# A change to a kernel

A Trainium2 kernel in raw Bass. Each change is traced through the code before it is run; then its result is given, and at the end why.

## The inputs

From the reference program:

~~~python
D_MODEL = 1024
BATCH = 1
SEQ = 512
DEPTH = 2
GRID_W = 64
CTX_LEN = 256
HEAD_DIM = 64
ATTN_DIM = D_MODEL // 2
N_Q_HEADS = ATTN_DIM // HEAD_DIM
N_KV_HEADS = N_Q_HEADS // 4
Q_PER_KV = N_Q_HEADS // N_KV_HEADS
KV_DIM = N_KV_HEADS * HEAD_DIM
GMLP_DIM = D_MODEL - ATTN_DIM
GMLP_GROUP_DIM = 128
N_GMLP_GROUPS = GMLP_DIM // GMLP_GROUP_DIM
CHUNK = 128
MIX_DIM = ATTN_DIM + GMLP_DIM
IN_DIM = ATTN_DIM + 2 * KV_DIM + 2 * GMLP_DIM
FF_DIM = 4 * D_MODEL
Q_BLOCK = 128
ROPE_THETA = 10000.0
EPS = 1e-6
N_MOD = 6
D_MIX = 1024
MLA_HEADS = 6
MLA_Q_RANK = 256
MLA_KV_RANK = 128
MLA_NOPE = 64
MLA_ROPE = 32
MLA_V = 64
POOL_WINDOWS = (2, 4, 8, 16)
POOL_GROUP = 64
POOL_WIDTH = POOL_GROUP * len(POOL_WINDOWS)
FOX_HEADS = 6
FOX_HEAD_DIM = 64
FOX_GATE_BIAS_INIT = 2.0
BLOCK_Q = 128
D_FF = 2816
IN_Q_A = MLA_Q_RANK
IN_KV_A = MLA_KV_RANK
IN_K_ROPE = MLA_ROPE
IN_POOL = POOL_WIDTH
IN_FOX_QKV = 3 * FOX_HEADS * FOX_HEAD_DIM
IN_FOX_F = FOX_HEADS
_drawn_inputs = setup_inputs
def setup_inputs(seed=0):
    out = dict(first_inputs(seed))
    for name, value in second_inputs(seed + 1).items():
        if name != "x":
            out[name + "_2"] = value
    return out
def setup_inputs(seed=0):
    import zlib
    import numpy as np
    out = dict(_drawn_inputs(seed))
    spreads = {}
    factors = {'ctx': 3.222,
     'norm1_g': 4.04,
     'q_norm_g': 8.0,
     'k_norm_g': 8.0,
     'gmlp_norm_g': 6.942,
     'b_spatial': 7.113,
     'norm2_g': 2.79,
     'ffn1_norm_2': 8.0,
     'mix_norm_2': 7.382,
     'q_a_norm_2': 8.0,
     'kv_a_norm_2': 21.626,
     'pool_scale_2': 8.0,
     'ffn2_norm_2': 8.0,
     'final_norm_2': 7.877}
    for name, (base, spread) in spreads.items():
        noise = np.random.default_rng([zlib.crc32(name.encode()), seed]).standard_normal(out[name].shape)
        drawn = base * np.exp(spread * noise) if base else spread * noise
        out[name] = __import__('jax').numpy.asarray(drawn.astype(out[name].dtype))
    for name, factor in factors.items():
        out[name] = (out[name] * factor).astype(out[name].dtype)
    return out
~~~

## The kernel

This version passes the check below. Parts that the changes do not touch are left out, as marked.

~~~python
import math
import numpy as np
import concourse.bass as bass
from concourse import mybir
F32 = mybir.dt.float32
F32R = mybir.dt.float32r
ALU = mybir.AluOpType
ACT = mybir.ActivationFunctionType
AX = mybir.AxisListType
P = 128
D = 1024
KD = D // P
T = 512
C = 256
TT = T // P
CT = C // P
EPS = 1e-6
L = 2
# ... lines 19 to 79 left out
def build_program(nc, a, out):
    from contextlib import ExitStack
    ctx = ExitStack()
    with ctx:
        slab = ctx.enter_context(nc.sbuf_tensor("slab", [P, 53120], F32))
        at = [nc.sbuf_base - 53120 * 4]
# ... lines 86 to 150 left out
        ps = ctx.enter_context(nc.psum_tensor("ps", [P, 8 * BANK], F32))
        ident = konst[:, K_IDENT:K_IDENT + P]
        def bank(b, n=BANK):
            return ps[:, b * BANK:b * BANK + n]
# ... lines 155 to 163 left out
        W = {"lat": T, "ctx": C}
        names = ("w_hi w_lo chunk_done z_taken gate_taken up_taken silu_ready relu_ready t_ready mid_hi mid_lo r_taken "
                 "sq_done sq_part sq_last rs_col rs_diag rs_cast sumsq sum_ready root_ready rstd_ready norm_t h_hi h_lo "
                 "warm_zero mod_used mod_taken mod_turned mod_added fd_free macc msum madd ws_turned ws_copied g_turned g_var g_root g_rs g_hat g_mixed gm_s gm_t gm_hi gm_lo "
                 "k_ms k_root k_rs k_n q_ms q_sum q_root q_rs q_rot q_fin k_his k_los q_his q_los v_turned v_copied "
# ... lines 169 to 173 left out
        dma_names = ("w_loaded0 w_loaded1 mod_loaded0 mod_loaded1 mod_loaded2 mod_loaded3 fd_loaded0 fd_loaded1 fd_loaded2 "
                     "ctx_loaded konst_loaded rows_loaded "
                     "x_loaded rope_loaded ws_loaded rf_loaded mla_loaded bd_loaded stored").split()
        S = {n: ctx.enter_context(nc.semaphore(n)) for n in names + dma_names}
# ... lines 178 to 182 left out
        for n in ("z_taken", "r_taken", "t_ready", "relu_ready", "mid_lo"):
# ... lines 184 to 194 left out
            def __getattr__(self, n):
                return self.spec[n]
            def at(self, name, k):
                return self.base[name] + k
        def add_norm(sets, a_col, b_col, to_h=True, block2=False):
            compact = to_h and any(s.chunks for s in stages)
            n = 1 if compact else len(sets)
            counts = dict(rs_col=1, rs_diag=sum(W[s] // P for s in sets), rs_cast=len(sets)) if compact else dict(rstd_ready=n)
            Stage("norm", dict(counts, sum_ready=1, root_ready=n, norm_t=KD * len(sets), h_hi=KD * len(sets),
                               h_lo=KD * len(sets)), sets=sets, a_col=a_col, b_col=b_col, to_h=to_h, block2=block2, compact=compact)
        def col(r):
            return lambda s, m: pc[:, r + m:r + m + 1]
        def no_shift(s, m):
            return zero_col[:, 0:1]
        Stage("setup", {})
        Stage("mod", {})
        for l in range(L):
            both = ("lat", "ctx")
            more = both if l < L - 1 else ("lat",)
            def a_col(i, l=l):
                return lambda s, m: gains[:, l, i, 0 if s == "lat" else 1, m:m + 1]
            def b_col(i, l=l):
                return lambda s, m: modv[:, l, 24 * i + m, (0 if s == "lat" else 1):(1 if s == "lat" else 2)]
            def gate(i, l=l):
# ... lines 219 to 225 stand in the diff
            for s in more[::-1]:
                nq = W[s] // P
                keys = C + T if s == "lat" else C
                U = 8 * nq
                groups = U * (2 if keys > BANK else 1)
                n_prep = 6 if s == "lat" else 8
                Stage("attention", dict(s_ready=U, s_max=U, p_exp=U, p_inv=U, p_norm=U, p_turned=groups, q_his=n_prep, q_los=n_prep,
                                        pt_act=groups // 2, pt_dve=groups // 2, pv_done=U // 2,
                                        ao_hi=4, ao_lo=4, gm_hi=4 * len(more) * (s == "lat"), gm_lo=4 * len(more) * (s == "lat")),
                      first=True, s=s, l=l, nq=nq, heads=8, qk=heads_qk, ahead=ahead, leads=s != "lat", last_keys=s == more[-1],
                      gm=[(s2, g) for s2 in more for g in range(4)] if s == "lat" else [])
                ahead = stages[-1]
            Stage("linear_r", dict(r_taken=8, sumsq=1, sq_part=1, sq_last=len(more)), 8, src="w_out", l=l, sets=more, gate=gate(0), group=None,
                  final=True, kt=KD, prep=None, block2=False)
            add_norm(more, a_col(1), b_col(1))
            for g in range(FF1_GROUPS):
                Stage("linear_sqrelu", dict(relu_ready=8, t_ready=8, mid_hi=8, mid_lo=8), 8, l=l, sets=more, group=g)
                last = g == FF1_GROUPS - 1
                ends = last and l == L - 1
                split_sq = len(more) * (last and not ends)
                Stage("linear_r", dict(r_taken=8, sumsq=1 * last, norm_t=8 * ends, h_hi=8 * ends, h_lo=8 * ends,
                                       sq_part=int(split_sq > 0), sq_last=split_sq), 8,
                      src="w_ff2", l=l, sets=more, gate=gate(1), group=g, final=last, kt=KD,
                      prep=(R_F1, hh_lat, hl_lat) if ends else None, block2=ends)
        lat = ("lat",)
        for l in range(L):
# ... lines 252 to 255 left out
            for part in ("ffn1", "mix", "ffn2"):
                if part == "mix":
                    Stage("linear_z2", dict(z_taken=16, sum_ready=1, root_ready=1, rstd_ready=1), 16, l=l, sets=lat)
# ... lines 259 to 264 left out
                    U = 12 * TT
                    Stage("attention", dict(s_ready=U, s_max=U, p_exp=U, p_inv=U, p_norm=U, p_turned=U, q_his=20, q_los=20, sel_done=6, o_zero=4, c_rows=4, c_lo=4, pt_act=U,
                                            pv_done=U // 2, ao_hi=6, ao_lo=6),
                          first=False, s="lat", l=l, nq=TT, heads=12, mixer=mixer, z2=z2, ahead=None, leads=False)
# ... lines 269 to 288 left out
        Stage("finish", dict(sum_ready=1, root_ready=1, rs_col=1, y_turned=1, y_copied=TT, y_scaled=TT))
# ... lines 290 to 317 left out
        for st in stages:
# ... lines 319 to 327 left out
        def feeds(st):
            return id(st) in feed_ends
# ... lines 330 to 355 left out
        mod_rows = scr[:, 10240:12288]
        def mod_cols(l, b):
            return modv[:, l, 4 * b:4 * b + 4, :]
        Z1_TILES = (4, 5, 10, 11, 12, 13, 0, 1, 2, 3, 6, 7, 8, 9)
        ws_raw = scr[:, 7424:7936].rearrange("p (g q) -> p g q", g=4)
        ws_t = scr[:, 7936:8448].rearrange("p (g q) -> p g q", g=4)
        ws_bias = scr[:, 8448:8960].rearrange("p (g q) -> p g q", g=4)
        k_rs = {"lat": scr[:, 5888:6400], "ctx": scr[:, 6400:6656]}
        def squares(t, s):
            if t == 2:
                return zt(4, s)
            if t == 3:
                return scr[:, 7424:7936] if s == "lat" else zt(5, s)
            if s == "lat":
                return scr[:, 9472:9984] if t == 1 else scr[:, 8960:9472]
            return scr[:, 256:512] if t == 1 else scr[:, 0:256]
        def z1_taken(t):
            return Z1_TILES.index(t) + 1
        def among_units(st, u):
            if not (st.first and st.last_keys):
                return None
            return ({1: "sums", 2: "biases", 3: "k0", 4: "hi", 5: "k1", 6: "rotate", 7: "turn", 8: "lo"} if st.l == 0 else
                    {1: "turn", 4: "k0", 6: "k1", 7: "hi", 9: "lo"}).get(u)
        def g_bank(g, s):
# ... lines 380 to 388 stand in the diff
        def q_scale(st, u):
            hd, qt = unit(st, u)
            t = qt + (TT if st.s == "ctx" else 0)
            return rq[:, t, hd:hd + 1]
        k_all = scr[:, 5120:5888]
        v_all = scr[:, 6656:7424].rearrange("p (t f) -> p t f", t=6)
        wq_b = scr[:, 0:1536].rearrange("p (k h m) -> p k h m", k=2, h=MLA_H)
        wkv_b = scr[:, 11392:12160].rearrange("p (a h f) -> p a h f", a=2, h=MLA_H)
        mla_kt = [scr[:, 1920 + 512 * i:2432 + 512 * i] for i in range(6)]
        mla_qt = [scr[:, 4992 + 512 * i:5504 + 512 * i] for i in range(6)]
        mla_sq = [scr[:, 8064 + 512 * i:8576 + 512 * i] for i in range(3)]
        mla_rs = [scr[:, 9600 + 512 * i:10112 + 512 * i] for i in range(2)]
        mla_tb = z[:, 10240:10752]
        pool_bd = scr[:, 11136:11392].rearrange("p (j m) -> p j m", j=2)
        ctx_hi, ctx_lo = ctx_scr[:, 0:2048], ctx_scr[:, 2048:4096]
        pool_a = ctx_lo[:, 0:1024].rearrange("p (j t) -> p j t", j=2)
        pool_b = ctx_lo[:, 1024:2048].rearrange("p (j t) -> p j t", j=2)
        fox_t = [ctx_hi[0:FOX_H, 512 * i:512 * i + 512] for i in range(4)]
        v_mla = z[:, 16 * T:16 * T + 4 * 384].rearrange("p (t f) -> p t f", t=4)
        x_free = x_ctx[:].rearrange("p k t -> p (k t)")
        def att_p(st, u, n):
            if st.first:
                p0 = (7424, 8192, 3584, 4352)[u % 4]
                return scr[:, p0:p0 + n]
            return (scr[:, 8064:8576], scr[:, 8576:9088], x_free[:, 512:1024], x_free[:, 1024:1536], x_free[:, 1536:2048])[u % 5][:, 0:n]
        def att_pt(st, u, c0, c1):
            p0 = (8960 + 768 * (u % 4)) if st.first else 9088 + 512 * (u % 4)
            return scr[:, p0 + c0:p0 + c1]
# ... lines 417 to 472 left out
        def steps(st, more):
            return range(units_of(st) + (0 if st.leads else more))
# ... lines 475 to 577 left out
        with nc.Block() as block:
            @block.sync
            def _(sp):
# ... lines 581 to 613 left out
                for st in stages:
                    if st.kind == "setup":
# ... lines 616 to 619 left out
                        for t in range(TT):
                            sp.dma_start(z[:, t * D:(t + 1) * D], a["x"][0, t * P:(t + 1) * P, :]).then_inc(S["x_loaded"], 16)
                        mod_load(0)
                        for t in range(CT):
                            sp.dma_start(z[:, (TT + t) * D:(TT + t + 1) * D], a["ctx"][0, t * P:(t + 1) * P, :]
# ... lines 625 to 632 left out
                    elif st.kind == "linear_z":
# ... lines 634 to 637 left out
                        for c in range(2 if st.l == 0 else 0, st.chunks):
                            load_chunk(st, c, c % 2, KD, w[:, :, Z1_TILES[c] * P:(Z1_TILES[c] + 1) * P])
                            if c == 3:
                                if st.chunk0:
                                    sp.wait_ge(S["chunk_done"], st.chunk0)
                                sp.dma_start(ws_raw[:, :, :], a["w_spatial"][st.l].rearrange("g p q -> p g q")
                                             ).then_inc(S["ws_loaded"], 16)
                                for g in range(4):
                                    sp.dma_start(ws_bias[:, g, :], a["b_spatial"][st.l, g:g + 1, :].to_broadcast([P, P])
                                                 ).then_inc(S["ws_loaded"], 16)
                            if feeds(st):
                                load_pieces(st, c - 2)
                    elif st.kind == "linear_z2":
# ... lines 651 to 654 left out
                        for c in range(16):
# ... lines 656 to 679 left out
                            else:
                                t = Z2_TILES[c]
                                c0 = 128 * t if t < 3 else 416 + 128 * (t - 3)
                                load_chunk(st, c, c % 2, KD, w[:, :, c0:c0 + P])
                    elif st.kind == "linear_r":
# ... lines 685 to 687 left out
                        if feeds(st):
# ... lines 689 to 691 left out
                    elif st.kind == "linear_sqrelu":
                        w = rows_of(a["w_ff1"][st.l], 0, KD)
                        if feeds(st):
# ... lines 695 to 703 left out
                    elif st.kind == "finish":
                        for t in range(TT):
# ... lines 706 to 709 left out
                        sp.wait_ge(S["stored"], 16 * TT)
            @block.tensor
            def _(pe):
# ... lines 713 to 804 left out
                def column_sums(n, b):
                    pe.wait_ge(S["macc"], n + 1)
                    l, blk = feed_blocks[n]
                    for m in range(4):
                        for c in range(conds_of(l, blk)):
                            mm = nc.tensor.matmul(bank(b)[:, 2 * m + c:2 * m + c + 1], feed_acc(n, c)[:, m * P:(m + 1) * P],
                                                  one_col[:], start=True, stop=True)
                    mm.then_inc(S["msum"], 1)
# ... lines 813 to 821 left out
                def sums_of(st, banks, name):
                    if feeds(st):
                        pe.wait_ge(S[name], st.at(name, 7))
                        for n, b in zip(feed_ends[id(st)], banks):
                            if turned_sums(n):
                                turn_sums(st, n, name)
                            else:
                                column_sums(n, b)
# ... lines 830 to 836 left out
                def beside_units(st, u):
                    z2, mx = st.z2, st.mixer
                    c, part = chunk_of(u), u % PART
                    if c < len(Z2_TILES):
                        if part == 0:
                            pe.wait_ge(S["w_lo"], z2.chunk0 + c + 1)
                            pe.wait_ge(S["z_taken"], z2.at("z_taken", max(c, Z2_AHEAD - 1) if c > Z2_AHEAD else Z2_AHEAD - 1))
# ... lines 844 to 847 left out
                    if u == 1:
                        pe.wait_ge(S["z_taken"], z2.at("z_taken", Z2_AHEAD))
# ... lines 850 to 869 left out
                    if u in (19, 22, 25):
# ... lines 871 to 875 left out
                        for t in range(TT):
# ... lines 877 to 883 left out
                def rotate(i):
                    nc.tensor.matmul(bank(7), konst[:, K_ROT64:K_ROT64 + P], zt(i), start=True, stop=True
                                     ).then_inc(S["q_rot"], 1)
# ... lines 887 to 898 left out
                for st in stages:
                    if st.kind == "setup":
# ... lines 901 to 904 left out
                        def turn_x(i0, i1):
                            for i in range(i0, i1):
# ... lines 907 to 913 left out
                        pe.wait_ge(S["x_loaded"], 16 * TT)
                        turn_x(0, 2 * TT)
# ... lines 916 to 919 left out
                    elif st.kind == "mod":
# ... lines 921 to 938 left out
                        turn_x(2 * TT, 2 * (TT + CT))
                        block(1)
                        pe.wait_ge(S["x_copied"], 2 * (TT + CT))
# ... lines 942 to 954 left out
                    elif st.kind == "norm":
# ... lines 956 to 962 left out
                        if not feeds(linear[[x.chunk0 for x in linear].index(st.chunk0) - 1]):
# ... lines 964 to 971 left out
                            pe.wait_ge(S["rs_diag"], st.at("rs_diag", i + 1))
                            mm = nc.tensor.matmul(rs_home(st, s)[:, t * P:(t + 1) * P], konst[:, K_AVG_D:K_AVG_D + P],
                                                  rs_diag[s][:, t * P:(t + 1) * P], start=True, stop=True)
                            if t == W[s] // P - 1:
                                mm.then_inc(S["rs_cast"], 1)
                        idle_products(2)
                    elif st.kind == "linear_z":
                        def free(c, s):
                            pe.wait_ge(S["z_taken"], c + (st.at("z_taken", 0) + s - 1))
                        def chunk(c, name):
                            hi, lo = h[name]
                            def before(k):
                                n = KD * (name == "ctx") + k + 1
                                pe.wait_ge(S["h_lo"], st.at("h_lo", n - 2 * KD))
                            return products(bank(up_banks[name] + c % 2, W[name]), c % 2, KD, hi, lo, W[name],
                                            before if c == 0 else None)
                        def g_turn(j):
                            for i, s, t in g_tiles(j, st.more):
                                mm = nc.tensor.transpose(g_bank(i, s)[:, t * P:(t + 1) * P], zt(10 + i, s)[:, t * P:(t + 1) * P], ident)
                            mm.then_inc(S["g_turned"], 1)
                        def g_mix(j):
                            pe.wait_ge(S["g_hat"], st.at("g_hat", j + 1))
                            for i, s, t in g_tiles(j, st.more):
# ... lines 995 to 1005 stand in the diff
                        for c in range(2):
                            pe.wait_ge(S["w_lo"], st.chunk0 + c + 1)
                            free(c, 0)
                        product_pair([bank(c, T) for c in range(2)], KD, hh_lat, hl_lat, T,
                                     lambda k: pe.wait_ge(S["h_lo"], st.at("h_lo", k + 1 - 2 * KD)))
                        for c, name in [(0, "ctx"), (1, "ctx")] + [(c, s) for c in range(2, 14) for s in st.more]:
                            if name == "lat":
                                pe.wait_ge(S["w_lo"], st.chunk0 + c + 1)
                                free(c, 0)
                            mm = chunk(c, name)
                            if name != (st.sets if c < 2 else st.more)[-1]:
                                continue
                            mm.then_inc(S["chunk_done"], 1)
                            if c == 2:
                                pe.wait_ge(S["z_taken"], st.at("z_taken", 2))
                                for s, b in (("lat", 2), ("ctx", 3)):
                                    mm = nc.tensor.matmul(bank(b, W[s]), konst[:, K_AVG64:K_AVG64 + P], squares(4, s),
                                                          start=True, stop=True)
                                mm.then_inc(S["k_ms"], 1)
                                for s, b in (("lat", 6), ("ctx", 7)):
                                    for t in range(W[s] // P):
                                        mm = nc.tensor.transpose(bank(b)[:, t * P:(t + 1) * P], zt(5, s)[:, t * P:(t + 1) * P], ident)
                                mm.then_inc(S["v_turned"], 1)
                            if c == 4:
                                pe.wait_ge(S["k_root"], st.at("k_root", 1))
                                pe.wait_ge(S["v_copied"], st.at("v_copied", 1))
                                pe.wait_ge(S["ws_loaded"], st.at("ws_loaded", 80))
                                for g in range(4):
                                    mm = nc.tensor.transpose(bank(2)[:, g * P:(g + 1) * P], ws_raw[:, g, :], ident)
                                mm.then_inc(S["ws_turned"], 1)
                                if feeds(st):
                                    column_sums(0, 7)
                            if c == 5:
                                pe.wait_ge(S["ws_copied"], st.at("ws_copied", 1))
                                g_turn(0)
                            if c == 6:
                                if feeds(st):
# ... lines 1043 to 1072 stand in the diff
                                pe.wait_ge(S["q_fin"], st.at("q_fin", 3))
                                rotate(2)
                        if not feeds(st):
                            pe.wait_ge(S["q_fin"], st.at("q_fin", 4))
                            rotate(3)
                    elif st.kind == "linear_z2":
                        mx = st.mixer
                        def h_ready(k):
                            pe.wait_ge(S["h_lo"], st.at("h_lo", k + 1 - KD))
                        for c in range(Z2_AHEAD):
                            pe.wait_ge(S["w_lo"], st.chunk0 + c + 1)
                            pe.wait_ge(S["z_taken"], st.at("z_taken", c - 1))
                            products(bank(c % 2), c % 2, KD, hh_lat, hl_lat, T, h_ready if c == 0 else None
                                     ).then_inc(S["chunk_done"], 1)
                            if c == 0:
                                norm_sum(st, {"lat": 4})
                            if c == 2:
                                pe.wait_ge(S["mla_sq"], mx.at("mla_sq", 1))
                                nc.tensor.matmul(bank(5), konst[:, K_AVG128:K_AVG128 + P], mla_sq[0], start=True, stop=True
                                                 ).then_inc(S["mla_ms"], 1)
                            if c == 3:
                                pe.wait_ge(S["mla_sq"], mx.at("mla_sq", 3))
                                for k in range(2):
                                    mm = nc.tensor.matmul(bank(4), konst[:, K_AVG256:K_AVG256 + P], mla_sq[1 + k],
# ... lines 1097 to 1129 left out
                    elif st.kind == "linear_r":
# ... lines 1131 to 1158 left out
                        elif tail(st):
                            run_linear(st, taken, down_banks, mid2, inputs="mid_lo", splits=[(0, 2, st.sets)])
                            for c in (2, 4, 6):
                                run_linear(st, taken, down_banks, mid2, splits=[(c, c + 2, st.sets)])
                                if c == 4:
                                    turn_y(st, range(4), range(TT))
# ... lines 1165 to 1174 left out
                    elif st.kind == "attention":
                        if st.first:
                            pe.wait_ge(S["z_taken"], st.at("z_taken", -1))
                            pe.wait_ge(S["gm_s"], st.at("gm_s", 0))
# ... lines 1179 to 1183 left out
                        def scores(u):
# ... lines 1185 to 1188 left out
                            if not st.first and u in (S_WIDE, S_WIDE + 1):
                                pe.wait_ge(S["z_taken"], st.z2.at("z_taken", len(Z2_TILES)))
                            dst = s_slot(st, u, n)
                            if st.first and u == 1:
                                pe.wait_ge(S["z_taken"], st.at("z_taken", 0))
                            if st.first:
# ... lines 1195 to 1198 left out
                                for c0 in range(0, n, BANK):
                                    c1 = min(n, c0 + BANK)
                                    nc.tensor.matmul(dst[:, c0:c1], q, k_hi[:, hd // 4, c0:c1], start=True, stop=False)
                                    mm = nc.tensor.matmul(dst[:, c0:c1], q, k_lo[hd // 4][:, c0:c1], start=False, stop=True)
# ... lines 1203 to 1234 left out
                        def values(st, v):
# ... lines 1236 to 1243 left out
                            if st.first and pair == 1 and qt == 0:
                                pe.wait_ge(S["q_fin"], st.qk.at("q_fin", 5))
# ... lines 1246 to 1253 left out
                            for kt in range(nk):
                                for r in range(2):
# ... lines 1256 to 1259 left out
                                    else:
                                        c0 = kt * P + 64 * r
                                        val = zt(11 + (hd - MLA_H) // 2)[:, c0:c0 + 64]
# ... lines 1263 to 1266 left out
                        for u in steps(st, lag(st) + 2):
                            if u < U:
                                scores(u)
                                if among_units(st, u) == "sums":
                                    pe.wait_ge(S["q_fin"], st.qk.at("q_fin", 4))
                                    column_sums(3, 7)
# ... lines 1273 to 1283 left out
                    elif st.kind == "finish":
                        pe.wait_ge(S["sumsq"], st.at("sumsq", 0))
                        for t in range(TT):
# ... lines 1287 to 1292 left out
            def _(act):
# ... lines 1294 to 1319 left out
                def prepare(qk, s, hd):
                    if s == "lat":
                        act.wait_ge(S["q_fin"], qk.at("q_fin", 2 + hd // 2))
                    else:
                        act.wait_ge(S["z_taken"], qk.at("z_taken", z1_taken(hd // 2)))
# ... lines 1325 to 1363 left out
                def prepare2(st, hd):
# ... lines 1365 to 1373 left out
                    else:
                        act.wait_ge(S["z_taken"], st.z2.at("z_taken", 12 + 2 * ((hd - MLA_H) // 2) - 1))
# ... lines 1376 to 1387 left out
                for st in stages:
                    if st.kind == "setup":
# ... lines 1390 to 1413 left out
                        def take_x(i0, i1):
                            for i in range(i0, i1):
                                act.wait_ge(S["x_turned"], i + 1)
                                t, k0 = i // 2, 4 * (i % 2)
                                dst = x_lat[:, k0:k0 + 4, t * P:(t + 1) * P] if t < TT else \
                                    x_ctx[:, k0:k0 + 4, (t - TT) * P:(t - TT + 1) * P]
# ... lines 1420 to 1423 left out
                        take_x(0, 2 * TT)
# ... lines 1425 to 1441 left out
                        act.wait_ge(S["x_copied"], 2 * TT)
                        square_x("lat", 0)
                        take_x(2 * TT, 2 * (TT + CT))
                        act.wait_ge(S["x_copied"], 2 * (TT + CT))
# ... lines 1446 to 1463 left out
                    elif st.kind == "linear_z2":
                        deferred_root(st)
                        mx = st.mixer
                        for c in range(Z2_AHEAD):
                            if c == 1:
                                act.wait_ge(S["rf_loaded"], mx.at("rf_loaded", 48))
                            if 1 <= c <= 3:
                                act.wait_ge(S["z_taken"], st.at("z_taken", c))
# ... lines 1472 to 1494 left out
                    elif st.kind == "linear_z":
                        up_banks = {"lat": 0, "ctx": 4}
                        def hat(j):
                            act.wait_ge(S["g_rs"], st.at("g_rs", j + 1))
                            for n, (g, s, t) in enumerate(g_tiles(j, st.more)):
                                o = nc.scalar.activation(zt(10 + g, s)[:, t * P:(t + 1) * P], g_bank(g, s)[:, t * P:(t + 1) * P],
                                                         ACT.Identity, bias=gmu[:, n, :], scale=grs[:, n, :])
                            o.then_inc(S["g_hat"], 1)
                        def g_root(j):
                            n = len(g_tiles(j, st.more))
                            act.wait_ge(S["g_var"], st.at("g_var", j + 1))
                            nc.scalar.activation(grs[:, 0:n, :], grs[:, 0:n, :], ACT.Sqrt).then_inc(S["g_root"], 1)
                        for c in range(st.chunks):
                            if c < 13:
                                split(st.chunk0 + c + 2, c % 2, KD if c < 12 else next_kt(st))
                            if c == 3:
                                act.wait_ge(S["k_ms"], st.at("k_ms", 1))
                                root(k_rs["lat"], bank(2))
                                root(k_rs["ctx"], bank(3, C)).then_inc(S["k_root"], 1)
                                act.wait_ge(S["v_turned"], st.at("v_turned", 1))
                                nc.scalar.activation(v_all[:, 2:6, :].rearrange("p t f -> p (t f)"), bank(6), ACT.Copy)
                                nc.scalar.activation(v_all[:, 0:2, :].rearrange("p t f -> p (t f)"), bank(7, C), ACT.Copy
                                                     ).then_inc(S["v_copied"], 1)
# ... lines 1518 to 1524 stand in the diff
                            sets = st.sets if c < 2 else st.more
                            for name in sets:
                                b = bank(up_banks[name] + c % 2, W[name])
                                if t < 4:
                                    o = nc.scalar.activation(zt(t, name), b, ACT.Identity, scale=pc[:, R_QK + st.l:R_QK + st.l + 1])
                                else:
                                    o = nc.scalar.activation(zt(t, name), b, ACT.Gelu_apprx_tanh if t >= 6 else ACT.Copy)
                            if t <= 4:
                                if t == 2:
                                    act.wait_ge(S["q_fin"], st.at("q_fin", 1))
                                for name in sets:
                                    o = nc.scalar.activation(squares(t, name), bank(up_banks[name] + c % 2, W[name]), ACT.Square)
                            o.then_inc(S["z_taken"], 1)
                            if c == 4:
                                act.wait_ge(S["ws_turned"], st.at("ws_turned", 1))
                                nc.scalar.activation(ws_t.rearrange("p g q -> p (g q)"), bank(2), ACT.Copy
                                                     ).then_inc(S["ws_copied"], 1)
                            if c in (7, 11):
                                hat((c - 7) // 4)
                            if c in (8, 9):
                                kv = c - 8
                                act.wait_ge(S["q_fin"], st.at("q_fin", 1))
                                for half in range(2):
                                    hi_copy(k_hi[64 * half:64 * half + 64, kv, :], k_all[64 * kv:64 * kv + 64, :]
                                            ).then_inc(S["k_his"], 1)
                            if c == 12:
                                if feeds(st):
                                    act.wait_ge(S["fd_free"], 16)
                                for hd in range(2):
                                    prepare(st, "ctx" if "ctx" in st.more else "lat", hd)
# ... lines 1555 to 1613 left out
                    elif st.kind == "attention":
# ... lines 1615 to 1626 left out
                        for u in steps(st, lag(st) + 3):
# ... lines 1628 to 1645 left out
                            if st.first and u >= 3 and u % 2 and u // 2 <= len(st.gm):
                                s2, g = st.gm[u // 2 - 1]
                                act.wait_ge(S["gm_t"], st.qk.at("gm_t", g + 1))
# ... lines 1649 to 1660 left out
                    elif st.kind == "finish":
                        use_table(ACT.Sqrt)
                        act.wait_ge(S["sum_ready"], st.at("sum_ready", 1))
                        root(rs_col[:, 0:TT], bank(y_bank(3, 1))[:, Y_SUMS:Y_SUMS + TT]).then_inc(S["root_ready"], 1)
                        act.wait_ge(S["rs_col"], st.at("rs_col", 1))
                        act.wait_ge(S["y_turned"], st.at("y_turned", 0))
                        for t in range(TT):
# ... lines 1668 to 1670 left out
            def _(dve):
# ... lines 1672 to 1763 left out
                def take_z2(z2, c):
                    dve.wait_ge(S["chunk_done"], z2.chunk0 + c + 1)
                    t = Z2_TILES[c]
                    if 5 <= t < 8:
                        nc.vector.scalar_tensor_tensor(zt(t), bank(c % 2 if c < Z2_AHEAD else 0), HD ** -0.5, rstd2, ALU.mult,
                                                       ALU.mult).then_inc(S["z_taken"], 1)
                    else:
                        nc.vector.tensor_tensor(zt(t), bank(c % 2 if c < Z2_AHEAD else 0), rstd2, ALU.mult
                                                ).then_inc(S["z_taken"], 1)
                def ahead_of_unit(st, u):
                    c = chunk_ends(u)
                    if c is not None:
                        take_z2(st.z2, c)
                        if c == len(Z2_TILES) - 1:
                            nc.vector.memset(marks[:, 0:1], 0.0).then_inc(S["z_taken"], 1)
# ... lines 1779 to 1801 left out
                def turn(qk, i, n, dst):
                    dve.wait_ge(S["q_rot"], qk.at("q_rot", n + 1))
                    if n:
                        dve.wait_ge(S["q_fin"], qk.at("q_fin", n))
# ... lines 1806 to 1808 left out
                    nc.vector.tensor_tensor(dst, zt(i), tmp, ALU.add).then_inc(S["q_fin"], 1)
# ... lines 1810 to 1815 left out
                for st in stages:
# ... lines 1817 to 1901 left out
                    elif st.kind == "linear_z":
                        add_biases()
                        def g_stats(j, first, last):
                            tiles = g_tiles(j, st.more)
# ... lines 1906 to 1909 left out
                            for n in range(first, last):
                                o = nc.vector.bn_aggr(mv[:, n, :], stats[:, n, :])
                            link(o)
                            if last == len(tiles):
                                nc.vector.tensor_scalar(grs[:, 0:last, :], mv[:, 0:last, 1:2], EPS, None, ALU.add
                                                        ).then_inc(S["g_var"], 1)
                        def g_rstd(j):
                            n = len(g_tiles(j, st.more))
                            dve.wait_ge(S["g_root"], st.at("g_root", j + 1))
                            link(nc.vector.reciprocal(grs[:, 0:n, :], grs[:, 0:n, :]))
                            nc.vector.scalar_tensor_tensor(gmu[:, 0:n, :], mv[:, 0:n, 0:1], -1.0, grs[:, 0:n, :], ALU.mult, ALU.mult
                                                           ).then_inc(S["g_rs"], 1)
                        def scaled(j):
                            dve.wait_ge(S["g_mixed"], st.at("g_mixed", j + 1))
                            for g in (2 * j, 2 * j + 1):
                                for s in st.more:
                                    nt = W[s] // P
                                    o = nc.vector.scalar_tensor_tensor(
                                        zt(10 + g, s).rearrange("p (t c) -> p t c", t=nt),
                                        g_bank(g, s).rearrange("p (t c) -> p t c", t=nt),
                                        pc[:, R_GM + 4 * st.l + g:R_GM + 4 * st.l + g + 1],
                                        ws_bias[:, g:g + 1, :].to_broadcast([P, nt, P]), ALU.mult, ALU.add)
                            o.then_inc(S["gm_s"], 1)
                        def modulation_done(n, b):
# ... lines 1934 to 1939 stand in the diff
                            if c < 13:
                                split(st.chunk0 + c + 2, c % 2, KD if c < 12 else next_kt(st))
                            if c == 4:
                                dve.wait_ge(S["k_root"], st.at("k_root", 1))
                                nc.vector.reciprocal(k_rs["lat"], k_rs["lat"])
                                nc.vector.reciprocal(k_rs["ctx"], k_rs["ctx"]).then_inc(S["k_rs"], 1)
                                dve.wait_ge(S["k_rs"], st.at("k_rs", 1))
                                gk = pc[:, R_QK + 2 + st.l:R_QK + 3 + st.l]
                                nc.vector.scalar_tensor_tensor(zt(4), zt(4), gk, k_rs["lat"], ALU.mult, ALU.mult
                                                               ).then_inc(S["k_n"], 1)
                                nc.vector.scalar_tensor_tensor(k_part("ctx"), zt(4, "ctx"), gk, k_rs["ctx"], ALU.mult, ALU.mult
                                                               ).then_inc(S["k_n"], 1)
                                modulation_done(0, 7)
                            if c == 5:
                                dve.wait_ge(S["rope_loaded"], 16)
                                dve.wait_ge(S["g_turned"], st.at("g_turned", 1))
                                g_stats(0, 0, half)
                            if c == 6:
                                g_stats(0, half, 2 * half)
# ... lines 1959 to 1978 stand in the diff
                                dve.wait_ge(S["q_root"], st.at("q_root", 1))
                                x = q_scales(st.more, 0, 4)
                                nc.vector.reciprocal(x, x).then_inc(S["q_rs"], 1)
                            if c == 12:
                                scaled(1)
                                turn(st, 2, 3, zt(2))
                                for hd in range(2):
                                    prepare(st.at("q_his", hd + 1), "ctx" if "ctx" in st.more else "lat", hd)
                    elif st.kind == "linear_z2":
                        deferred_rstd(st)
                        mx = st.mixer
                        u2 = z[:, 3 * T:5 * T].rearrange("p (j t) -> p j t", j=2)
                        ft = zt(15)[0:FOX_H, :]
                        def normed(k, r, rs):
                            nc.vector.scalar_tensor_tensor(zt(k), zt(k), pc[:, r:r + 1], rs, ALU.mult, ALU.mult
                                                           ).then_inc(S["mla_n"], 1)
                        for c in range(Z2_AHEAD):
                            if c == 4:
                                dve.wait_ge(S["mla_root"], mx.at("mla_root", 2))
                                link(nc.vector.reciprocal(mla_rs[0], mla_rs[0]))
                            if c == 5:
                                link(nc.vector.reciprocal(mla_rs[1], mla_rs[1]))
                                normed(2, R_KVA + st.l, mla_rs[1])
                            if c == 6:
                                rope_query(mx, 0)
                                rope_query(mx, 1)
                            if c == 7:
                                dve.wait_ge(S["z_taken"], st.at("z_taken", 4))
# ... lines 2007 to 2033 left out
                    elif st.kind == "linear_r":
                        add_biases()
                        def pair(c, nkt):
                            for s in range(2):
                                if feeds(st):
# ... lines 2039 to 2066 left out
                        if feeds(st):
# ... lines 2068 to 2072 left out
                    elif st.kind == "linear_sqrelu":
                        add_biases()
                        def pair(c, nkt):
                            for s in range(2):
                                if feeds(st):
# ... lines 2078 to 2090 left out
                        if feeds(st):
# ... lines 2092 to 2117 left out
                    elif st.kind == "attention":
# ... lines 2119 to 2131 left out
                        for u in steps(st, lag(st) + 3):
                            if not st.first:
                                ahead_of_unit(st, u)
                            if u < U:
# ... lines 2136 to 2139 left out
                                if st.first:
                                    if u == 0:
                                        dve.wait_ge(S["q_rs"], st.at("q_rs", 0))
# ... lines 2143 to 2181 left out
                    elif st.kind == "finish":
                        dve.wait_ge(S["root_ready"], st.at("root_ready", 1))
                        nc.vector.reciprocal(rs_col[:, 0:TT], rs_col[:, 0:TT]).then_inc(S["rs_col"], 1)
                        dve.wait_ge(S["rs_col"], st.at("rs_col", 1))
                        for t in range(TT):
                            dve.wait_ge(S["y_turned"], st.at("y_turned", int(t == TT - 1)))
# ... lines 2188 to 2190 left out
            def _(pool):
# ... lines 2192 to 2207 left out
                nc.gpsimd.memset(marks[:, 3:4], 0.0).then_inc(S["z_taken"], 2)
# ... lines 2209 to 2212 left out
                for st in stages:
# ... lines 2214 to 2224 left out
                    elif st.kind == "linear_z":
                        for g in range(4):
                            pool.wait_ge(S["gm_s"], st.at("gm_s", 1 + g // 2))
                            pool.wait_ge(S["z_taken"], st.at("z_taken", z1_taken(6 + g)))
                            for s in st.more:
                                o = nc.gpsimd.tensor_tensor(zt(6 + g, s), zt(10 + g, s), zt(6 + g, s), ALU.mult)
                            o.then_inc(S["gm_t"], 1)
# ... lines 2232 to 2249 left out
                    elif st.kind == "linear_z2":
# ... lines 2251 to 2256 left out
                        pool.wait_ge(S["z_taken"], st.at("z_taken", 6))
# ... lines 2258 to 2285 left out
~~~

## The check

Each version is built for the chip and then run in the instruction-level simulator with its race detector on. The run must end, and the outputs must be finite and agree with the reference within bounds. A version can fail by a data race, a semaphore race, a deadlock, NaN or inf, wrong values, a read of memory that it has not written, or a refusal by the build. The simulator fills memory that was never written with NaN and refuses most reads of bytes that still belong to an earlier tile.

## Change 1, to the kernel above

~~~diff
--- before.py
+++ after.py
@@ -219,7 +219,7 @@
                 return lambda s, m: modv[:, l, bass.ds(24 * i + 16 + m, 1), 0 if s == "lat" else 1]
             add_norm(both, a_col(0), b_col(0))
             Stage("linear_z", dict(z_taken=14, ws_turned=1, ws_copied=1, g_turned=2, g_var=2, g_root=2, g_rs=2, g_hat=2, g_mixed=2,
-                                   gm_s=2, gm_t=4, ws_loaded=80, k_ms=1, k_root=1, k_rs=1, k_n=2, q_ms=1, q_sum=1, q_root=1, q_rs=1, q_rot=5, q_fin=5,
+                                   gm_s=2, gm_t=4, ws_loaded=80, k_ms=1, k_root=1, k_rs=1, k_n=2, q_ms=3, q_sum=3, q_root=1, q_rs=1, q_rot=5, q_fin=5,
                                    k_his=4, k_los=4, q_his=2, q_los=2, v_turned=1, v_copied=1), 14, w="w_in", l=l, sets=both, more=more)
             heads_qk = stages[-1]
             ahead = None
@@ -380,9 +380,10 @@
             return bank((2, 6)[g % 2]) if s == "lat" else ps[:, 3 * BANK + C * (g % 2):3 * BANK + C * (g % 2) + C]
         def g_tiles(j, sets):
             return [(2 * j + i, s, t) for i in range(2) for s in sets for t in range(W[s] // P)]
+        Q_SUMS = 64
         def q_sums(b, sets, i0, i1):
             nt = TT + CT * ("ctx" in sets)
-            return bank(b)[:, 0:8 * nt].rearrange("p (t h) -> p t h", h=8)[:, :, 2 * i0:2 * i1]
+            return bank(b)[:, Q_SUMS:Q_SUMS + 8 * nt].rearrange("p (t h) -> p t h", h=8)[:, :, 2 * i0:2 * i1]
         def q_scales(sets, i0, i1):
             nt = TT + CT * ("ctx" in sets)
             return rq[:, 0:nt, 2 * i0:2 * i1]
@@ -995,11 +996,12 @@
                                 mm = nc.tensor.matmul(g_bank(i, s)[:, t * P:(t + 1) * P], zt(10 + i, s)[:, t * P:(t + 1) * P],
                                                       ws_t[:, i, :], start=True, stop=True)
                             mm.then_inc(S["g_mixed"], 1)
-                        def q_squares():
+                        def q_squares(i0, i1):
+                            pe.wait_ge(S["z_taken"], st.at("z_taken", z1_taken(i1 - 1)))
                             for s in st.more:
                                 for t in range(W[s] // P):
-                                    for i in range(4):
-                                        c0 = 8 * (t + TT * (s == "ctx")) + 2 * i
+                                    for i in range(i0, i1):
+                                        c0 = Q_SUMS + 8 * (t + TT * (s == "ctx")) + 2 * i
                                         mm = nc.tensor.matmul(bank(7)[:, c0:c0 + 2], squares(i, s)[:, t * P:(t + 1) * P],
                                                               konst[:, K_AVG64:K_AVG64 + P:HD], start=True, stop=True)
                             mm.then_inc(S["q_ms"], 1)
@@ -1043,30 +1045,31 @@
                                     pe.wait_ge(S["madd"], 2)
                                 pe.wait_ge(S["k_n"], st.at("k_n", 2))
                                 rotate(4)
-                            if c == 7 and feeds(st):
+                            if c == 7:
                                 pe.wait_ge(S["q_fin"], st.at("q_fin", 1))
-                                column_sums(1, 7)
+                                if feeds(st):
+                                    column_sums(1, 7)
+                                q_squares(0, 1)
                             if c == 8:
                                 g_mix(0)
                                 if feeds(st):
                                     pe.wait_ge(S["madd"], 3)
-                                pe.wait_ge(S["q_fin"], st.at("q_fin", 1))
-                                pe.wait_ge(S["z_taken"], st.at("z_taken", z1_taken(0)))
+                                pe.wait_ge(S["q_sum"], st.at("q_sum", 1))
                                 rotate(0)
                             if c == 9:
                                 pe.wait_ge(S["gm_s"], st.at("gm_s", 1))
                                 g_turn(1)
+                                pe.wait_ge(S["q_fin"], st.at("q_fin", 2))
                                 if feeds(st):
-                                    pe.wait_ge(S["q_fin"], st.at("q_fin", 2))
                                     column_sums(2, 7)
+                                q_squares(1, 2)
                             if c == 10:
                                 if feeds(st):
                                     pe.wait_ge(S["madd"], 4)
-                                pe.wait_ge(S["q_fin"], st.at("q_fin", 2))
-                                pe.wait_ge(S["z_taken"], st.at("z_taken", z1_taken(3)))
-                                q_squares()
+                                pe.wait_ge(S["q_sum"], st.at("q_sum", 2))
+                                q_squares(2, 4)
                             if c == 11:
-                                pe.wait_ge(S["q_sum"], st.at("q_sum", 1))
+                                pe.wait_ge(S["q_sum"], st.at("q_sum", 3))
                                 rotate(1)
                             if c == 12:
                                 g_mix(1)
@@ -1518,7 +1521,7 @@
                             if c in (7, 11):
                                 g_root((c - 7) // 4)
                             if c == 11:
-                                act.wait_ge(S["q_sum"], st.at("q_sum", 1))
+                                act.wait_ge(S["q_sum"], st.at("q_sum", 3))
                                 root(q_scales(st.more, 0, 4), q_scales(st.more, 0, 4)).then_inc(S["q_root"], 1)
                             act.wait_ge(S["chunk_done"], st.chunk0 + c + 1)
                             t = Z1_TILES[c]
@@ -1934,6 +1937,9 @@
                             if feeds(st):
                                 due.append((feed_ends[id(st)][n], b))
                                 add_biases()
+                        def take_sums(n, i0, i1):
+                            dve.wait_ge(S["q_ms"], st.at("q_ms", n))
+                            nc.vector.tensor_copy(q_scales(st.more, i0, i1), q_sums(7, st.more, i0, i1)).then_inc(S["q_sum"], 1)
                         half = len(g_tiles(0, st.more)) // 2
                         for c in range(st.chunks):
                             add_pieces(st, c)
@@ -1959,20 +1965,21 @@
                                 turn(st, 4, 0, k_part("lat"))
                             if c == 7:
                                 g_rstd(0)
+                                take_sums(1, 0, 1)
                                 modulation_done(1, 7)
                             if c == 8:
                                 dve.wait_ge(S["ws_loaded"], st.at("ws_loaded", 80))
                                 scaled(0)
                                 turn(st, 0, 1, zt(0))
                             if c == 9:
+                                take_sums(2, 1, 2)
                                 modulation_done(2, 7)
                                 dve.wait_ge(S["g_turned"], st.at("g_turned", 2))
                                 g_stats(1, 0, half)
                                 lower_k(st, 0)
                             if c == 10:
                                 g_stats(1, half, 2 * half)
-                                dve.wait_ge(S["q_ms"], st.at("q_ms", 1))
-                                nc.vector.tensor_copy(q_scales(st.more, 0, 4), q_sums(7, st.more, 0, 4)).then_inc(S["q_sum"], 1)
+                                take_sums(3, 2, 4)
                             if c == 11:
                                 g_rstd(1)
                                 turn(st, 1, 2, zt(1))
~~~

### Trace

1. The hunks, in order.
- Stage counts: `q_ms` and `q_sum` go from 1 to 3 in `linear_z`.
- `Q_SUMS = 64`: the square sums move in bank 7 from column 0 to column 64, in `q_sums`.
- `q_squares(i0, i1)`: takes a tile range, waits on `z_taken`, and writes columns from `Q_SUMS`.
- PE, c 7 to 11: three calls (0,1), (1,2), (2,4). The `q_fin` waits become unconditional, two `z_taken` waits move into the function, and `rotate(0)` and `rotate(1)` wait on `q_sum` 1 and 3.
- ACT, c 11: the root waits on `q_sum` 3.
- DVE: a new `take_sums(n, i0, i1)` runs at c 7, 9 and 10.

2. Indices. With both sets nt = 4 + 2 = 6, so the view covers columns 64 to 112. With lat alone it is 64 to 96. The writer uses `c0 = Q_SUMS + 8 * (t + TT * (s == "ctx")) + 2 * i`. For ctx t=1, i=3 this is 64 + 40 + 6 = 110, with two columns up to 112. For lat t=0, i=0 it is 64. Reader slice `2 * i0:2 * i1` for (1,2) gives h 2 and 3, which are the columns tile 1 wrote. The destination `rq[:, 0:nt, 2 * i0:2 * i1]` has the same [128, nt, 2] or [128, nt, 4] shape. The three ranges 0:2, 2:4, 4:8 cover all eight heads. Every slice copied has been written by its own call.

3. Does each call see its squares? `Z1_TILES` puts tile 0 at position 6, so `z1_taken(0)` is 7, and tiles 1, 2, 3 give 8, 9, 10. ACT writes `squares(t, name)` before `o.then_inc(S["z_taken"], 1)`, with the increment on the last Square instruction. Call (0,1) waits for 7, (1,2) for 8, (2,4) for 10. Tile 2's square overwrites `zt(4)`, and ACT guards that by `q_fin` 1, which is untouched. Tile 3's lat square goes over `ws_raw`. PE turned that at c 4 and signalled `ws_turned`, on which ACT waits at c 4.

4. Bank 7 at c 7. Its previous content is `rotate(4)`, read by DVE in `turn(st, 4, 0, ...)`, whose last instruction gives `q_fin` 1. PE waits for `q_fin` 1 before anything, in both the feeding and the other case. PE then issues `column_sums(1, 7)` into columns 0 to 7 if feeding, and `q_squares(0, 1)` from column 64.
Can DVE read the column sums while PE still writes squares in the same bank? The Trainium skill's PSUM page makes a same-bank, same-quadrant access by two engines a collision even at disjoint columns. DVE's order at c 7 is `g_rstd(0)`, then `take_sums(1, 0, 1)` with a wait on `q_ms` 1, then `modulation_done(1, 7)`. The `q_ms` increment sits on the last squares matmul, and matmuls complete in program order, so both PE writes are over before either DVE read. The order of those two DVE lines is what closes it.

5. Does a start=True matmul of the squares destroy the column sums? It clears written bits over the bank, not data, and every product here is a single start/stop group. Column sums in 0 to 7 and squares in 64 to 111 do not overlap, so the sums stay readable.

6. Bank 7 at c 8. `rotate(0)` overwrites all 512 columns. It waits on `madd` 3 when feeding, which covers `modulation_done(1, 7)`, and on `q_sum` 1, which covers the copy. The removed `q_fin` 1 wait stands at c 7 earlier on the same queue, and the removed `z_taken` 7 wait is inside `q_squares(0, 1)`. `zt(0)` is therefore written before it is read.

7. Bank 7 at c 9. DVE's `turn(st, 0, 1, zt(0))` gives `q_fin` 2, and PE waits on it before the column sums and the squares of tile 1. DVE at c 9 first takes `q_ms` 2, then `modulation_done(2, 7)`. Same protection as at c 7.

8. Bank 7 at c 10 and 11. PE waits for `madd` 4 when feeding and for `q_sum` 2, so both DVE reads of the bank are done before the squares of tiles 2 and 3. `rotate(1)` waits for `q_sum` 3. It reads `zt(1)`, covered by `z_taken` 8 waited at c 9. Since `q_fin` 2 was waited at c 9 too, nothing lost a guard. The body of `add_biases` is left out, but `due` gains these entries only in `modulation_done`, after `take_sums`.

9. Can the new DVE waits form a cycle? At c 7 DVE needs `q_ms` 1. PE needs `q_fin` 1 (DVE c 6, issued already), `z_taken` 7 (ACT c 6) and, when feeding, `macc` 2, which was already needed for the msum at this place. ACT's `hat(0)` needs `g_rs` 1, given by `g_rstd(0)` ahead of `take_sums`. PE's `g_mix(0)` at c 8 needs `g_hat` 1, so it can proceed.
At c 9 DVE needs `q_ms` 2. PE needs `gm_s` 1 and `q_fin` 2 (both DVE c 8), `q_rot` 2 having come from PE c 8, and `z_taken` 8 from ACT c 7. Before `z_taken` 8, its `split` aside, ACT c 7 needs `g_var` 1 (DVE c 6) and chunk 7. `g_turn(1)` comes before, so DVE's `g_turned` 2 wait later is met.
At c 10 DVE needs `q_ms` 3. PE needs `q_sum` 2 and `madd` 4 from DVE c 9 and `z_taken` 10 from ACT c 9. ACT c 9's own waits, `split` aside, are chunk 9 and `q_fin` 1. No cycle. Each split stands at the head of its trip, before the new waits, so the next chunk's weights are ready too.

10. Semaphore values. Each `q_squares` call increments once and each `take_sums` once, three each, matching the stage counts. Layer 1's base is thus 3. PE cannot post `q_ms` 2 until after `q_sum` 1, so increments alternate with waits. Only PE raises `q_ms` and only DVE raises `q_sum`.

11. `rq` itself. ACT's root at c 11 waits for `q_sum` 3, the last of three in-order DVE copies on that engine, then `q_root` and reciprocal follow as before. Layer 1's first copy into `rq` comes at c 7, later than attention of layer 0 by a whole feed-forward block and its chained waits, so older readers are finished.

12. Forecast. The riskiest new access is `modulation_done(1, 7)` reading bank 7 next to the squares matmuls. `take_sums` with its `q_ms` wait ahead of it, and `madd` plus `q_sum` before the next PE write, close it. Counts, columns and waits agree, and no fault was found in the printed lines. The version should pass.

Verdict before the run: it passes the check (chance of passing: 92 in 100).

### Result

The version passed the check.

## Why change 1 passed

A near version failed with a data race:

~~~text
PsumBankConflict: PSUM bank conflict (core 0): DVE READ(ps) and the earlier PE WRITE(ps) both use PSUM bank 7, partitions 0-31, and nothing orders them: the earlier instruction is PE instruction #555 and engine DVE is only synchronized with PE instructions through #549.
Prior Instruction I-2036 :  PE Matmult out=[dt.float32@ps_set+3688:[[4096, 128], [1, 2]]] in=[dt.float32@konst_78_set+512:[[1024, 128], [64, 2]], dt.float32@scr_62_set+128:[[12288, 128], [1, 128]]] start_tensor_calc=True stop_tensor_calc=True tile_size=(128, 128) tile_position=(0, 0)  update:S[q_ms]++1
[cut]
~~~

From that version to this one:

~~~diff
--- before.py
+++ after.py
@@ -1966,6 +1966,6 @@
                             if c == 7:
                                 g_rstd(0)
+                                take_sums(1, 0, 1)
                                 modulation_done(1, 7)
-                                take_sums(1, 0, 1)
                             if c == 8:
                                 dve.wait_ge(S["ws_loaded"], st.at("ws_loaded", 80))
@@ -1973,6 +1973,6 @@
                                 turn(st, 0, 1, zt(0))
                             if c == 9:
+                                take_sums(2, 1, 2)
                                 modulation_done(2, 7)
-                                take_sums(2, 1, 2)
                                 dve.wait_ge(S["g_turned"], st.at("g_turned", 2))
                                 g_stats(1, 0, half)
~~~

Column sums and query square sums now share bank 7: columns 0 to 7 and 64 to 111. At c 7 PE issues `column_sums(1, 7)` and then `q_squares(0, 1)`. `msum` covers only the first. DVE runs `take_sums(1, 0, 1)` first. Its wait on `q_ms` sits behind the last squares matmul, so both PE writes are complete before either DVE read.

The near version ran `modulation_done(1, 7)` first. The message's write at ps+3688 is column 104 of bank 7 (3688 - 3584). That is 64 + 8·(1 + 4) + 0: tile 0, ctx, t = 1, the sixth and last matmul of the call, with `update:S[q_ms]++1`. DVE was ordered only through #549, and #555 is six later. So #549 is likely the last column-sum matmul and the read likely the one in `modulation_done`; the message cuts off before naming it. The c 9 swap has the same shape; no run shows it failing.

The rule comes from the message and the Trainium skill's PSUM page: two engines in one bank and quadrant need an order, even at disjoint columns. Before the next PE write, `madd` (when feeding) and `q_sum` close the other side.

The trace in hindsight. The forecast was right. Step 4 decided it, with step 7 repeating it for c 9: "The order of those two DVE lines is what closes it", which is exactly what the near version reverses. The recount agrees: view 64 to 112, last ctx column start 110, `z1_taken` values 7, 8, 9, 10, `q_rot` 2 from c 8, three increments of each semaphore.

Some claims rest on left-out lines: in step 8 that `due` gains these entries only in `modulation_done`, in step 9 the waits inside `split`, in step 10 that no other engine raises `q_ms` or `q_sum`, and in step 11 the older readers of `rq`. The pass shows that the simulator met no deadlock or race there; it settles nothing about the chip.

To carry over. When a second group of matmuls is added to a PSUM bank and quadrant behind one that another engine will read, check that the reader's first access waits for the later group, or that the later group waits for the read, even if the columns are disjoint.
